# A change to a kernel

A Trainium2 kernel in raw Bass. Each change is traced through the code before it is run; then its result is given, and at the end why.

## The inputs

From the reference program:

~~~python
D_MODEL = 1024
BATCH = 1
SEQ = 1024
DEPTH = 1
RET_HEADS = 4
RET_DK = 128
RET_DV = 256
RET_CHUNK = 128
NSA_HEADS = 8
NSA_KV_GROUPS = 2
NSA_GROUP_HEADS = NSA_HEADS // NSA_KV_GROUPS
NSA_DK = 64
CMP_BLOCK = 32
CMP_STRIDE = 16
CMP_HIDDEN = 256
SEL_BLOCK = 64
SEL_TOPK = 8
WINDOW = 512
D_FF = 2816
CONV_W = 3
EPS = 1e-6
NEG = -1e30
FORCE = 1e9
IN_SIZES = (RET_HEADS * RET_DK, RET_HEADS * RET_DK, RET_HEADS * RET_DV, RET_HEADS * RET_DV,
            NSA_HEADS * NSA_DK,
            NSA_KV_GROUPS * NSA_DK, NSA_KV_GROUPS * NSA_DK, NSA_KV_GROUPS * NSA_DK,
            NSA_KV_GROUPS * NSA_DK, NSA_KV_GROUPS * NSA_DK, NSA_KV_GROUPS * NSA_DK,
            3 * NSA_HEADS, D_MODEL, D_MODEL)
N_IN = sum(IN_SIZES)
_first_inputs = first_inputs
_narrow_inputs = first_inputs
D_MIX = D_MODEL
D_RWKV = D_MIX // 2
D_S5 = D_MIX - D_RWKV
RWKV_HEAD = 64
N_RWKV_HEADS = D_RWKV // RWKV_HEAD
LORA_W = 64
LORA_A = 64
LORA_G = 128
S5_CH = 16
S5_STATE = 64
def setup_inputs(seed=0):
    out = dict(first_inputs(seed))
    for name, value in second_inputs(seed + 1).items():
        if name != "x":
            out[name + "_2"] = value
    return out
def setup_inputs(seed=0):
    import zlib
    import numpy as np
    out = dict(_drawn_inputs(seed))
    spreads = {}
    factors = {'cmp_b1_v': 3.581,
     'b_ada_2': 8.0,
     'rw_w2_2': 8.0,
     'rw_a0_2': 8.0,
     'rw_a2_2': 4.957,
     'rw_k_k_2': 23.07,
     'rw_k_a_2': 7.902,
     'rw_lnx_w_2': 32.166,
     'rw_lnx_b_2': 200.0,
     's5_a_re_2': 64.0,
     's5_a_im_2': 64.0,
     's5_log_dt_2': 64.0,
     's5_b_re_2': 64.0,
     's5_b_im_2': 64.0,
     's5_c_re_2': 64.0,
     's5_c_im_2': 64.0,
     's5_b_glu_2': 28.746,
     's5_gain_2': 24.631}
    for name, (base, spread) in spreads.items():
        noise = np.random.default_rng([zlib.crc32(name.encode()), seed]).standard_normal(out[name].shape)
        drawn = base * np.exp(spread * noise) if base else spread * noise
        out[name] = __import__('jax').numpy.asarray(drawn.astype(out[name].dtype))
    for name, factor in factors.items():
        out[name] = (out[name] * factor).astype(out[name].dtype)
    return out
~~~

## The kernel

This version passes the check below. Parts that the changes do not touch are left out, as marked.

~~~python
from contextlib import ExitStack, contextmanager
import numpy as np
import concourse.bass as bass
from concourse import mybir
P = 128
F32 = mybir.dt.float32
F32R = mybir.dt.float32r
ACT = mybir.ActivationFunctionType
ALU = mybir.AluOpType
AX = mybir.AxisListType.X
S = 1024
D = 1024
KD = D // P
NT = S // P
HALF = 512
NH = S // HALF
# ... lines 17 to 24 left out
NSA_H, NSA_G, NSA_D = 8, 2, 64
NC_PAD, N_CMP = 64, 63
# ... lines 27 to 49 left out
def phase(nc, mem, names, banks=(), keep=(), drop=()):
    with ExitStack() as ctx:
# ... lines 52 to 57 left out
        psum = {n: ctx.enter_context(nc.psum_tensor(f"{n}_{nc.next_id()}", shape, dt)) for n, shape, dt in banks}
# ... lines 59 to 94 left out
def gemm(nc, mem, name, n_units, k_tiles, weight, rhs, epilogue, extra="", norm=None, first=None, then=None, after=None, keep=(), drop=()):
# ... lines 96 to 98 left out
    names += "acc_read0 acc_read1 " + extra + (norm.SEMS if norm else "")
    banks = [(n, [P, NH, HALF], F32) for n in ("acc0", "acc1", "tot")[0:3 if norm else 2]]
# ... lines 101 to 106 left out
    with phase(nc, mem, names, banks, keep, drop) as (block, s, ps):
        acc = [ps["acc0"], ps["acc1"]]
        if norm:
            norm.programs(block, s, ps["tot"], NORM_AT)
# ... lines 111 to 119 left out
        def _(pool):
            for u in range(ready_units, last_unit):
# ... lines 122 to 130 left out
                if norm and u == norm.pool_unit:
                    norm.pool_part(pool)
# ... lines 133 to 135 left out
        def _(pe):
            for u in range(n_units):
# ... lines 138 to 142 left out
                ready = (lambda k: norm.ready(pe, k)) if norm and u == 0 else None
                three_pass(nc, acc[b], w_hi[b], w_lo[b], hi, lo, k_tiles, ready=ready).then_inc(s[f"products_done{b}"], 1)
        epilogue(block, s, acc, ps)
def pool_high(nc, out, x, one):
    return nc.gpsimd.tensor_tensor(out, x, one.unsqueeze(2).broadcast_to(x.shape), ALU.mult)
def three_pass(nc, acc, w_hi, w_lo, hi, lo, k_tiles, w_cols=slice(0, P), ready=None):
    last = None
    for k in range(k_tiles):
        if ready:
            ready(k)
        last = tile_products(nc, acc, w_hi, w_lo, hi, lo, k, k_tiles, w_cols)
    return last
def tile_products(nc, acc, w_hi, w_lo, hi, lo, k, k_tiles, w_cols=slice(0, P), halves=NH):
    for i, (w, x) in enumerate(((w_hi, hi), (w_hi, lo), (w_lo, hi))):
        for t in range(halves):
            last = nc.tensor.matmul(acc[:, t, :], w[:, k, w_cols], x[:, k, t * HALF:(t + 1) * HALF],
# ... lines 159 to 164 left out
PRM = {}
# ... lines 166 to 171 left out
ADA = 256
# ... lines 173 to 178 left out
START_SEMS = ("const_loaded ones_set gain_in x_in0 x_in1 x_in2 x_in3 x_in4 x_in5 x_in6 x_in7 rows_zero rows_loaded rows_turned prm_done "
              "squared inverted root_done diag_done start_step raw_turned raw_copied norm_turned mid_done hi_done lo_done ")
class FirstTiles:
# ... lines 182 to 228 left out
    def dve_part(self, dve, s, normed, rows_ps):
# ... lines 230 to 242 left out
        def middle(i):
            if i == 0:
                dve.wait_ge(s["gain_in"], 16)
            if i >= 2:
                dve.wait_ge(s["hi_done"], i - 1)
                dve.wait_ge(s["lo_done"], i - 1)
# ... lines 249 to 253 left out
        def low(i):
            c = slice(i * P, (i + 1) * P)
            dve.wait_ge(s["hi_done"], i + 1)
            nc.vector.tensor_tensor(env["lo"][:, :, c], self.mid[i % 2][:], env["hi"][:, :, c], ALU.subtract).then_inc(s["lo_done"], 1)
        for r in range(PRM_ROWS):
            nc.vector.memset(self.rows[r][:], 0.0).then_inc(s["rows_zero"], 1)
        nc.vector.memset(env["ones"][:], 1.0).then_inc(s["ones_set"], 1)
# ... lines 261 to 301 left out
RMS_SEMS = "squared0 squared1 summed total root_done diag_done root_turned row_done rstd_done norm_step hi_done lo_done first_low mid_done modulated "
def rms_programs(nc, mem, env, block, s, tot, name, at, tails, act_middle=None, ready_sums=None):
    xT, ones, ident = env["xT"], env["ones"], env["ident"]
# ... lines 305 to 342 left out
    def _(pe):
        if not ready_sums:
            pe.wait_ge(s["summed"], KD)
        for i in range(NT):
            last = nc.tensor.matmul(tot[:, 0, i:i + 1], sums[:, i * P:(i + 1) * P], ones[:, 0:1], start=True, stop=True)
# ... lines 348 to 357 left out
class SplitNorm:
# ... lines 359 to 362 left out
    def programs(self, block, s, tot, at, act_middle=None):
# ... lines 364 to 366 left out
        def tails(rstd, mid):
            self.mid = mid
            def act_tail(act):
                for k in range(KD):
                    act.wait_ge(s["mid_done"], k + 1)
                    if scale is not None:
                        nc.scalar.activation(mid[k % 2][:], mid[k % 2][:], ACT.Identity, bias=prm[:, shift + k:shift + k + 1],
# ... lines 374 to 376 left out
            def dve_tail(dve):
                for k in range(KD):
                    if k == 2:
                        self.first_low(dve)
                    if k >= 3:
                        dve.wait_ge(s["lo_done"], k - 2)
# ... lines 383 to 389 left out
    def first_low(self, dve):
        nc, hi, lo = self.nc, self.env["hi"], self.env["lo"]
        dve.wait_ge(self.s["hi_done"], 1)
        nc.vector.tensor_tensor(lo[:, 0, :], self.mid[0][:], hi[:, 0, :], ALU.subtract).then_inc(self.s["first_low"], 1)
        dve.wait_ge(self.s["first_low"], 1)
    def pool_part(self, pool):
        nc, hi, lo = self.nc, self.env["hi"], self.env["lo"]
        for k in range(1, KD):
            pool.wait_ge(self.s["hi_done"], k + 1)
            nc.gpsimd.tensor_tensor(lo[:, k, :], self.mid[k % 2][:], hi[:, k, :], ALU.subtract).then_inc(self.s["lo_done"], 1)
    def ready(self, pe, k):
        if k == 0:
            pe.wait_ge(self.s["first_low"], 1)
# ... lines 403 to 408 stand in the diff
        ones, ident = self.env["ones"], self.env["ident"]
        gain, scale, shift, name = self.gain, self.scale, self.shift, self.name
        compact = self.mem.at(f"{name}_compact", at + 12, [P, 2 * NT])
        diag = self.mem.at(f"{name}_diag", at, [P, 2 * NT, P])
        self.mid = mid = [self.mem.at(f"{name}_mid{b}", at + 16 + 4 * b, [P, S]) for b in range(2)]
        both_rstd, first_rstd = (x.rearrange("p h t -> p (h t)") for x in (tot, other))
        first, second = compact[:, 0:NT], compact[:, NT:2 * NT]
        self.s = s
        @block.tensor
        def _(pe):
            for j, sums in enumerate(self.sums):
                for i in range(NT):
                    last = nc.tensor.matmul(tot[:, 0, j * NT + i:j * NT + i + 1], sums[:, i * P:(i + 1) * P], ones[:, 0:1], start=True, stop=True)
            last.then_inc(s["total"], 1)
            for j, (first_tile, out) in enumerate(((NT, tot), (0, other))):
                for h in range(NH):
                    tile = first_tile + h * NT // 2
                    pe.wait_ge(s["diag_done"], (j * NH + h + 1) * NT // 2)
                    last = nc.tensor.matmul(out[:, h, :], ones[:], diag[:, tile:tile + NT // 2, :], start=True, stop=True)
                last.then_inc(s["rstd_done"], 1)
        @block.scalar
        def _(act):
# ... lines 431 to 435 left out
            for k in range(KD):
                act.wait_ge(s["mid_done"], k + 1)
                nc.scalar.activation(mid[k % 2][:], mid[k % 2][:], ACT.Identity, bias=prm[:, shift + k:shift + k + 1],
# ... lines 439 to 442 left out
        def _(dve):
# ... lines 444 to 449 left out
            for k in range(KD):
                if k == 2:
                    self.first_low(dve)
                if k >= 3:
                    dve.wait_ge(s["lo_done"], k - 2)
# ... lines 455 to 461 left out
def norm_out(nc, mem, env, name, gain, out, sums):
    xT, prm, ident, ones = env["xT"], env["prm"], env["ident"], env["ones"]
# ... lines 464 to 467 left out
    TURNS = 3
    banks = [("tot", [P, HALF], F32)] + [(f"turn{b}", [P, KD, P], F32) for b in range(TURNS)]
    with phase(nc, mem, "gains_ready total norm_step root_done stored turned0 turned1 turned2 read0 read1 read2 ", banks) as (block, s, ps):
        tot = ps["tot"]
        @block.tensor
        def _(pe):
            for i in range(NT):
                last = nc.tensor.matmul(tot[:, i:i + 1], sums[:, i * P:(i + 1) * P], ones[:, 0:1], start=True, stop=True)
# ... lines 476 to 517 left out
ADA_W = 4 * P
class Modulation:
    SEMS = "ada_in0 ada_in1 ada_step ada_part ada_summed ada_taken "
    def __init__(self, nc, mem, env, name, w_ada, first, count, raw_at, part_at):
        self.nc, self.prm, self.ones, self.w_ada, self.first, self.count = nc, env["prm"], env["ones"], w_ada, first, count
        self.raw = [mem.at(f"{name}_ada_raw{i}", a, [P, KD, ADA_W]) for i, a in enumerate(raw_at)]
        self.part = [mem.at(f"{name}_ada_part{i}", part_at + 2 * i, [P, ADA_W]) for i in range(2)]
    def load(self, sp, s, i):
        n, c = len(self.raw), self.first + i
        if i >= n:
            sp.wait_ge(s["ada_part"], i - n + 1)
        sp.dma_start(self.raw[i % n][:], self.w_ada[:, :, c * ADA_W:(c + 1) * ADA_W]).then_inc(s[f"ada_in{i % n}"], 16)
    def weigh(self, dve, s, i):
        nc, n = self.nc, len(self.raw)
        raw, part = self.raw[i % n], self.part[i % 2]
        factor = lambda k: self.prm[:, PRM["c_2"] + k:PRM["c_2"] + k + 1]
        dve.wait_ge(s[f"ada_in{i % n}"], 16 * (i // n + 1))
        if i >= 2:
            dve.wait_ge(s["ada_summed"], i - 1)
        steps = Steps(dve, s["ada_step"], (KD - 1) * i)
        steps.link(nc.vector.tensor_scalar(part[:], raw[:, 0, :], factor(0), None, ALU.mult))
        for k in range(1, KD):
            last = nc.vector.scalar_tensor_tensor(out=part[:], in0=raw[:, k, :], scalar=factor(k), in1=part[:], op0=ALU.mult, op1=ALU.add)
# ... lines 541 to 558 stand in the diff
    m_hi, m_lo = merged
    raw, w_hi, w_lo = mem.weights
    gates = [mem.at(f"outs_gate{i}", a, [P, S]) for i, a in enumerate((192, 196, 88, 92))]
    other = [mem.at(f"outs_other{b}", 56 + 4 * b, [P, S]) for b in range(2)]
    stage = [mem.at(f"outs_stage{b}", 64 + 4 * b, [P, S]) for b in range(2)]
    sq = mem.at("outs_sq", 202.5, [P, S])
    NG, K_NSA = len(gates), 4
    N = 2 * KD
    tiles_of = lambda u: K_NSA if u < KD else KD
    weight = lambda u: w_nsa(u) if u < KD else w_out(u - KD)
# ... lines 569 to 575 stand in the diff
            return u // 2 + u % 2
        @block.sync
        def _(sp):
            def load_gate(u):
                if u >= NG:
                    sp.wait_ge(s[f"acc_read{u % 2}"], (u - NG) // 2 + 1)
                sp.dma_start(gates[u % NG][:], projT[(GB + u) * P:(GB + u + 1) * P, :]).then_inc(s[f"gate_in{u % NG}"], 16)
            def load_other(u):
                if u >= 2:
                    sp.wait_ge(s["summed"], u - 1)
                sp.dma_start(other[u % 2][:], yaT[u * P:(u + 1) * P, :]).then_inc(s[f"other_in{u % 2}"], 16)
            load_gate(0)
            load_other(0)
            for u in range(1, N):
# ... lines 590 to 598 left out
                if 0 <= u - KD - 1 < mod.count:
                    mod.load(sp, s, u - KD - 1)
# ... lines 601 to 612 left out
        def _(pe):
            for u in range(N):
# ... lines 615 to 621 left out
                three_pass(nc, acc[b], w_hi[b], w_lo[b], x_hi, x_lo, n, ready=ready).then_inc(s[f"products_done{b}"], 1)
                if 0 <= u - KD - 1 < mod.count:
                    mod.column_sums(pe, s, u - KD - 1, ada)
# ... lines 625 to 651 left out
        def _(dve):
            tt = nc.vector.tensor_tensor
            def merge(u):
# ... lines 655 to 659 left out
                tt(halves(stage[b][:]), acc[b][:], halves(gates[u % NG][:]), ALU.mult).then_inc(s[f"acc_read{b}"], 1)
# ... lines 661 to 666 left out
            def add(u):
# ... lines 668 to 670 left out
                tt(x, x, acc[b][:], ALU.add).then_inc(s[f"acc_read{b}"], 1)
# ... lines 672 to 684 left out
            for u in range(KD):
                add(u)
                add_square(u)
                if 0 <= u - 2 < mod.count:
                    mod.take(dve, s, u - 2, ada)
                if u < mod.count:
                    mod.weigh(dve, s, u)
# ... lines 692 to 709 left out
def feed_forward(nc, mem, env, name, up, down, kind, norm, sums, spill, xsave, gate=None):
    xT, prm, ident, ones = env["xT"], env["prm"], env["ident"], env["ones"]
    gain, scale, shift = norm
# ... lines 713 to 754 left out
    with phase(nc, mem, names, [(f"bk{i}", [P, NH, HALF], F32) for i in range(4)]) as (block, s, ps):
        bank = lambda i: ps[f"bk{i // 2}"][:, i % 2, :]
        tot = ps["bk3"]
        rstd = tot[:].rearrange("p h t -> p (h t)")
        a0, b0 = ps["bk0"], ps["bk1"]
        bank_a, bank_b, bank_c = (lambda p, i=i: bank(4 * (p % 2) + i) for i in range(3))
# ... lines 761 to 764 left out
        def part(p, n, r):
# ... lines 766 to 848 left out
        def _(pool):
            def low(slot, source, count):
                pool.wait_ge(s[f"high{slot}"], count)
                nc.gpsimd.tensor_tensor(a_lo[:, slot], source, a_hi[:, slot], ALU.subtract).then_inc(s[f"low{slot}"], 1)
            low(A11_B11, part(0, 0, 0), 1)
            low(S4_B22, part(0, 1, 0), 1)
            low(A12_B21, part(0, 0, 1), 1)
            low(A22_T4, part(0, 1, 1), 1)
# ... lines 857 to 860 left out
            low(A11_B11, part(1, 0, 0), 2)
            low(A12_B21, part(1, 0, 1), 2)
            low(A22_T4, part(1, 1, 1), 2)
            low(A11_B11, part(2, 0, 0), 3)
            for p in range(2, FT):
                low(A12_B21, part(p, 0, 1), p + 1)
                if p < LAST:
                    low(A11_B11, part(p + 1, 0, 0), p + 2)
                low(A22_T4, part(p, 1, 1), p + 1)
        @block.tensor
        def _(pe):
            def norm_sums():
                for i in range(NT):
                    last = nc.tensor.matmul(tot[:, 0, i:i + 1], in_sums[:, i * P:(i + 1) * P], ones[:, 0:1], start=True, stop=True)
                last.then_inc(s["total"], 1)
                for half, made in enumerate(("diag_low", "diag_high")):
                    pe.wait_ge(s[made], 1 if half == 0 else NT // 2)
                    nc.tensor.matmul(tot[:, half, :], ones[:], diag[:, half * NT // 2:(half + 1) * NT // 2, :],
# ... lines 879 to 925 left out
            def p2(p):
                pe.wait_ge(s["low3"], p + 1)
                if p >= 3:
                    pe.wait_ge(s["c11_read"], p - 2)
                product(A12_B21, bank_b(p), True)
# ... lines 931 to 946 left out
            def down_product(i, n):
# ... lines 948 to 954 left out
                out = bank(4 * BANK_SET[q] + n)
# ... lines 956 to 959 left out
            def down_step(i):
                for n in range(4):
                    last = down_product(i, n)
                last.then_inc(s["uses_done"], 1)
            def down_end():
                for n in range(4):
                    for i in range(N_STEP - EDGE, N_STEP):
                        last = down_product(i, n)
                        if n == 3:
                            last.then_inc(s["uses_done"], 1)
                        elif i == N_STEP - 1:
                            last.then_inc(s["bank_done"], 1)
            norm_sums()
# ... lines 973 to 981 stand in the diff
                p4(p)
                p3(p)
            for n in ("c11_read", "c12_read", "c21_read"):
                pe.wait_ge(s[n], LAST - 1)
            for i in range(HF):
                down_step(i)
            for n in ("c11_read", "c12_read", "c21_read"):
                pe.wait_ge(s[n], LAST)
            for i in range(HF, N_STEP - EDGE):
                down_step(i)
            down_end()
        @block.scalar
        def _(act):
            def high(slot, source, count):
                nc.scalar.activation(a_hi[:, slot], source, ACT.Copy).then_inc(s[f"high{slot}"], 1)
            def first_high():
                act.wait_ge(s["raw_in0"], 32)
                high(A11_B11, part(0, 0, 0), 1)
                high(S4_B22, part(0, 1, 0), 1)
                high(A12_B21, part(0, 0, 1), 1)
                high(A22_T4, part(0, 1, 1), 1)
            def high_11(p):
# ... lines 1004 to 1008 left out
                high(A11_B11, part(p, 0, 0), p + 1)
# ... lines 1010 to 1012 left out
            def high_12(p):
                if p == 1:
                    act.wait_ge(s["first_done"], 1)
                else:
                    act.wait_ge(s["done3"], p - 1)
                high(A12_B21, part(p, 0, 1), p + 1)
            def high_22(p):
# ... lines 1020 to 1023 left out
                high(A22_T4, part(p, 1, 1), p + 1)
# ... lines 1025 to 1037 left out
            def copy_s1(p):
                act.wait_ge(s["done0"], p)
                if p >= 2:
                    act.wait_ge(s["c11_read"], p - 1)
                nc.scalar.activation(s1[:], bank_a(p), ACT.Copy).then_inc(s["s1_done"], 1)
# ... lines 1043 to 1091 left out
                    by = {} if g is None else dict(scale=prm[:, g + k:g + k + 1])
                    nc.scalar.activation(sq[i][n % 2][:], xT[:, k, half * HALF:(half + 1) * HALF], ACT.Square, **by).then_inc(s["square_done"], 1)
            act.wait_ge(s["norm_step"], 2)
            nc.scalar.activation(compact[:], compact[:], ACT.Sqrt).then_inc(s["root_done"], 1)
            act.wait_ge(s["root_done"], 1)
            for i in range(NT // 2, NT):
                nc.scalar.activation(diag[:, i, :], ident[:], ACT.Copy, scale=compact[:, i:i + 1]).then_inc(s["diag_high"], 1)
            first_high()
            for k in range(KD):
                act.wait_ge(s["mid_done"], k + 1)
                if scale is not None:
                    nc.scalar.activation(h[:, k, :], h[:, k, :], ACT.Identity, bias=prm[:, shift + k:shift + k + 1],
                                         scale=prm[:, scale + k:scale + k + 1]).then_inc(s["modulated"], 1)
                    act.wait_ge(s["modulated"], k + 1)
# ... lines 1106 to 1117 stand in the diff
            high_s4(1)
            activate(0)
            high_t(A22_T4, T4, "t4_made")
            high_12(2)
            copy_u3(1)
            high_sums(2)
            for p in range(1, FT):
                if p >= 2:
                    high_s4(p)
                    activate(p - 1)
                    copy_u2(p)
                    if p < LAST:
                        high_sums(p + 1)
                        high_12(p + 1)
# ... lines 1132 to 1135 left out
                if p < LAST:
                    high_s3(p + 1)
                    copy_s1(p + 1)
# ... lines 1139 to 1153 left out
        def _(dve):
# ... lines 1155 to 1180 left out
            def low_t(slot, t, count):
                dve.wait_ge(s["t_high"], count)
# ... lines 1183 to 1194 left out
            def make_s1_s2_s4(p):
# ... lines 1196 to 1199 left out
                steps.link(tt(a_sum[:, S1_T1], part(p, 1, 0), part(p, 1, 1), ALU.add))
                tt(a_sum[:, S2_T2], a_sum[:, S1_T1], part(p, 0, 0), ALU.subtract).then_inc(s["s12_made"], 1)
                dve.wait_ge(s["s12_made"], p)
                tt(s4[:], part(p, 0, 1), a_sum[:, S2_T2], ALU.subtract).then_inc(s["s4_made"], 1)
# ... lines 1204 to 1207 left out
            def make_s3(p):
                if p >= 2:
                    dve.wait_ge(s["done4"], p - 1)
                tt(a_sum[:, S3_T3], part(p, 0, 0), part(p, 1, 0), ALU.subtract).then_inc(s["s3_made"], 1)
# ... lines 1212 to 1235 left out
            def convolve(p):
# ... lines 1237 to 1249 left out
                bias = prm[:, PRM["conv_b"] + f:PRM["conv_b"] + f + 1]
                if p >= 2:
                    dve.wait_ge(s["gt_made"], p // 2)
                steps.link(nc.vector.tensor_scalar(out[:], a, w[2], bias, ALU.mult, ALU.add))
# ... lines 1254 to 1319 left out
            def add_down(q, n):
# ... lines 1321 to 1328 left out
                x, out = xT[:, k, half * HALF:(half + 1) * HALF], bank(4 * BANK_SET[q] + n)
# ... lines 1330 to 1409 left out
def projections_and_retention(nc, mem, env, w_in, projT, Y, s5d, N_, selT, ocmp, then, ins):
# ... lines 1411 to 1468 left out
    bias = mem.at("cmp_bias", 190, [P, NSA_H, NC_PAD])
# ... lines 1470 to 1472 left out
    before = mem.at("cmp_before", 196, [P, N_BLK, N_BLK])
# ... lines 1474 to 1491 left out
    banks = [("acc0", [P, NH, HALF], F32), ("acc1", [P, NH, HALF], F32), ("tot", [P, NH, HALF], F32), ("turn", [P, HALF], F32), ("s5", [P, HALF], F32)]
    with phase(nc, mem, names, banks, keep=("unit_stored0", "unit_stored1")) as (block, s, ps):
        acc = [ps["acc0"], ps["acc1"]]
# ... lines 1495 to 1518 left out
        def _(sp):
# ... lines 1520 to 1572 left out
            def load_tile(i):
# ... lines 1574 to 1582 left out
                sp.dma_start(bias[:], ins["k_cmpbias"][:, i]).then_inc(s["bias_in"], 16)
# ... lines 1584 to 1669 left out
        def _(pe):
# ... lines 1671 to 1818 left out
            def first_products(half, k):
                c = slice(half * HALF, (half + 1) * HALF)
                for b in range(2):
                    last = tile_products(nc, acc[b][:, half:half + 1, :], w_hi[b], w_lo[b], hi[:, :, c], lo[:, :, c], k, KD, halves=1)
# ... lines 1823 to 1825 left out
            for i in range(NT):
# ... lines 1827 to 1829 left out
                if i == 5:
                    for b in range(2):
                        pe.wait_ge(s[f"weight_split{b}"], 1)
                    pe.wait_ge(s["lo_done"], NT // 2)
# ... lines 1834 to 1839 left out
            pe.wait_ge(s["lo_done"], NT)
# ... lines 1841 to 1844 left out
            for u in range(2, N):
# ... lines 1846 to 1848 left out
                for k in range(KD):
                    last = tile_products(nc, acc[b], w_hi[b], w_lo[b], hi, lo, k, KD)
# ... lines 1851 to 1864 left out
        def _(act):
            def store(u):
# ... lines 1867 to 1871 left out
                nc.scalar.activation(stage[b][:, 0, :], acc[b][:, 0, :], ACT.Copy, **by).then_inc(s[f"acc_half{b}"], 1)
# ... lines 1873 to 1928 left out
            def hidden_act(j):
# ... lines 1930 to 1932 left out
                for i in range(2):
                    nc.scalar.activation(hid[:, i, :, 0:N_CMP], hid_ps[:, i, :, 0:N_CMP], ACT.Gelu_apprx_tanh,
                                         bias=prm[:, b1 + i:b1 + i + 1]).then_inc(s["hid_act_done"], 1)
# ... lines 1936 to 2006 left out
        def _(dve):
            steps = Steps(dve, s["vector_step"])
            def read_half(u):
# ... lines 2010 to 2014 left out
                if NQ <= PROJ_UNITS[u] < KCR:
                    nc.vector.tensor_scalar(stage[b][:, 1, :], acc[b][:, 1, :], NSA_D ** -0.5, None, ALU.mult).then_inc(s[f"acc_read{b}"], 1)
                else:
                    nc.vector.tensor_copy(stage[b][:, 1, :], acc[b][:, 1, :]).then_inc(s[f"acc_read{b}"], 1)
# ... lines 2019 to 2198 left out
            def s5_turns(known):
                top = lambda ri: turns[:, ri, :, known:known + 1].broadcast_to([P, GP, n])
                n = min(known, NCK - 1 - known)
                part = lambda ri, at: turns[:, ri, :, at:at + n]
# ... lines 2203 to 2205 left out
                last = complex_product(part(0, known + 1), part(1, known + 1), part(0, 1), part(1, 1), top(0), top(1), t0, t1)
# ... lines 2207 to 2237 left out
            def tile_softmax(i):
                dve.wait_ge(s["scores_done"], i + 1)
                dve.wait_ge(s["bias_in"], 16 * (i + 1))
                tt(e[:], sc, bias[:], ALU.add).then_inc(s["scores_taken"], 1)
# ... lines 2242 to 2353 left out
class SplitTiles:
# ... lines 2355 to 2357 left out
    def programs(self, block, s, tot, at):
# ... lines 2359 to 2365 left out
        def _(dve):
            for k in range(KD):
                dve.wait_ge(s["hi_done"], k + 1)
                nc.vector.tensor_tensor(lo[:, k, :], x(k), hi[:, k, :], ALU.subtract).then_inc(s["lo_done"], 1)
    def pool_part(self, pool):
        pass
    def ready(self, pe, k):
        pe.wait_ge(self.s["lo_done"], k + 1)
# ... lines 2374 to 2383 left out
class SplitTilesAndKeys(SplitTiles):
    SEMS = "hi_done lo_done keys_in keys_high keys_rest edges_in query_in query_step query_split second_in second_step second_split "
# ... lines 2386 to 2391 left out
    def programs(self, block, s, tot, at):
# ... lines 2393 to 2406 left out
        def _(act):
            act.wait_ge(s["lo_done"], KD)
# ... lines 2409 to 2449 left out
def nsa_attend(nc, mem, env, N, projT, selT, ocmp, then, ins):
# ... lines 2451 to 2459 left out
    banks = [(f"sc{b}", [P, S], F32) for b in range(2)] + [(f"{n}{b}", [P, HALF], F32) for n in ("pt", "ob") for b in range(2)]
# ... lines 2461 to 2464 left out
    GROUPS, before = [], []
# ... lines 2466 to 2472 left out
    with phase(nc, mem, names, banks, drop=left) as (block, s, ps):
# ... lines 2474 to 2573 left out
        def _(act):
            def exps(j):
# ... lines 2576 to 2581 left out
                nc.scalar.activation(prob[j % 4][:, 0:n], ps[f"sc{b}"][:, 0:n], ACT.Exp, bias=small[b][:, 0:1],
# ... lines 2583 to 2631 left out
def gated_epilogue(nc, mem, name, gate, store):
# ... lines 2633 to 2635 left out
    def epilogue(block, s, acc, ps):
# ... lines 2637 to 2648 left out
        def _(dve):
            def body(p, b):
# ... lines 2651 to 2653 left out
                nc.vector.tensor_tensor(halves(st[b][:]), acc[b][:], halves(gbuf[b][:]), ALU.mult).then_inc(s[f"acc_read{b}"], 1)
# ... lines 2655 to 2661 left out
RWKV_BANKS = [f"{n}{b}" for n in "XWPQ" for b in range(2)]
# ... lines 2663 to 2680 left out
def rwkv_bank_uses():
    at, count = {}, {b: 0 for b in RWKV_BANKS}
    def use(banks, *key):
        for b in banks.split():
            at[(b, *key)] = count[b]
            count[b] += 1
# ... lines 2687 to 2755 left out
def rwkv(nc, mem, env, zT, rw, ins, then, channel):
# ... lines 2757 to 2791 left out
    banks = [(n, [P, 2, HALF], F32) for n in "XWPQ"]
# ... lines 2793 to 2796 left out
    with phase(nc, mem, names, banks, drop=left) as (block, s, ps):
        X, W, PB, QB = (ps[n] for n in "XWPQ")
# ... lines 2799 to 2806 left out
        def _(sp):
# ... lines 2808 to 2825 left out
            channel.load(sp, s["channel_in"])
# ... lines 2827 to 2829 left out
        def _(pe):
# ... lines 2831 to 2876 left out
            def pair_products(f, g):
# ... lines 2878 to 2880 left out
                n, bank = ("Q", QB) if g % 2 else ("P", PB)
# ... lines 2882 to 2884 left out
                for m, (left, right) in enumerate(((a, kk), (k, kk), (a, r), (k, r))):
                    for j in range(2):
                        for q in range(2):
                            c = 4 * g + 2 * j + q
                            t = slice(c * L, (c + 1) * L)
                            for h in range(2):
                                last = nc.tensor.matmul(bank[rows[q], h, (2 * m + j) * L:(2 * m + j + 1) * L], left[rows[h], t], right[rows[h], t],
# ... lines 2892 to 2978 left out
            def transitions(f, n2):
                n, bank = ("Q", QB) if n2 else ("X", X)
                for q in range(2):
                    free(pe, f"{n}{q}", "gh", f, n2)
                for gs in range(2):
                    g = 2 * n2 + gs
                    for j in range(2):
                        c = [slice(((2 * kind + gs) * 2 + j) * L, ((2 * kind + gs) * 2 + j + 1) * L) for kind in range(2)]
                        for h in range(2):
                            x = 2 * h + j
                            for q in range(2):
                                nc.tensor.matmul(bank[rows[h], q, c[0]], XA[gs][rows[q], x, 0:L], nat[g][rows[q], j, 0, rows[h]],
                                                 start=True, stop=True, skip_group_check=True)
                            for q in range(2):
                                nc.tensor.matmul(bank[rows[h], q, c[1]], nat[g][rows[q], j, 0, rows[h]], XA[gs][rows[q], x, L:P],
                                                 start=True, stop=False, skip_group_check=True)
                                last = nc.tensor.matmul(bank[rows[h], q, c[1]], nat[g][rows[q], j, 1, rows[h]], nat[g][rows[q], j, 2, rows[h]],
# ... lines 2996 to 3130 left out
        def _(act):
            def decay(f):
                for t in range(NH):
                    written(act, f"W{t}", "decay", f)
                    nc.scalar.activation(sig[:, halves[t]], W[:, t, :], ACT.Sigmoid, bias=col("rw_w0_2", f)).then_inc(s[f"read_W{t}"], 1)
            def rate(f):
                for t in range(NH):
                    written(act, f"W{t}", "rate", f)
                    nc.scalar.activation(a[:, halves[t]], W[:, t, :], ACT.Sigmoid, bias=col("rw_a0_2", f)).then_inc(s[f"read_W{t}"], 1)
# ... lines 3140 to 3143 left out
            def mixed(f):
                for t in range(NH):
                    taken(act, f"W{t}", "rate", f)
                nc.scalar.activation(mix[:], a[:], ACT.Identity, bias=one_less[:, f:f + 1], scale=col("rw_k_a_2", f)).then_inc(s["mix_done"], 1)
# ... lines 3148 to 3194 left out
            def affine(f):
                for t in range(NH):
                    taken(act, f"W{t}", "spread", f)
                nc.scalar.activation(Y[f % 2][:], Y[f % 2][:], ACT.Identity, bias=col("rw_lnx_b_2", f), scale=col("rw_lnx_w_2", f)).then_inc(s["y_affine"], 1)
# ... lines 3199 to 3331 left out
        def _(dve):
# ... lines 3333 to 3369 left out
            def pair_masks(f, g):
                n, bank = ("Q", QB) if g % 2 else ("P", PB)
                for h in range(2):
                    written(dve, f"{n}{h}", "m", f, g)
                    tt(M[g][:, h], bank[:, h, :].rearrange("p (m j c) -> p m j c", m=4, j=2),
# ... lines 3375 to 3379 left out
            def kind_of(bank, kind):
                return bank[:, :, kind * 4 * L:(kind + 1) * 4 * L].rearrange("p q (c t) -> p c q t", t=L)
# ... lines 3382 to 3392 left out
            def transitions(f, n2):
                n, bank = ("Q", QB) if n2 else ("X", X)
# ... lines 3395 to 3398 left out
                st.do(tt(fold(GT), kind_of(bank, 0), fold(eyew), ALU.add))
                for q in range(2):
                    nc.vector.tensor_copy(fold(H)[:, :, q, :], kind_of(bank, 1)[:, :, q, :]).then_inc(s[f"read_{n}{q}"], 1)
# ... lines 3402 to 3528 left out
                st.do(tt(y[:, halves[t]], y[:, halves[t]], gate_w[:, halves[t]], ALU.mult))
            st.wait()
            for t in range(NH):
                written(dve, f"W{t}", "spread", T - 1)
                tt(y[:, halves[t]], y[:, halves[t]], W[:, t, :], ALU.mult).then_inc(s[f"read_W{t}"], 1)
                taken(dve, f"W{t}", "spread", T - 1)
                tt(y[:, halves[t]], y[:, halves[t]], gate_b[:, halves[t]], ALU.add).then_inc(s["y_last"], 1)
            for t in range(NH):
                dve.wait_ge(s["high"], T + t)
                tt(lo[:, T - 1, halves[t]], y[:, halves[t]], hi[:, T - 1, halves[t]], ALU.subtract).then_inc(s["low"], 1)
def second_mixer_out(nc, mem, env, weight, sums, xmid, gate, tiles, mod):
    xT, prm, hi, lo = env["xT"], env["prm"], env["hi"], env["lo"]
    raw, w_hi, w_lo = mem.weights
# ... lines 3542 to 3548 stand in the diff
        tiles.programs(block, s)
        @block.sync
        def _(sp):
            for u in range(1, KD):
                b = u % 2
                if u >= 3:
                    sp.wait_ge(s[f"weight_split{b}"], loads_of(u) - 1)
                sp.dma_start(raw[b][:], weight(u)).then_inc(s[f"weight_loaded{b}"], 16)
                if 0 <= u - FIRST_CHUNK - 1 < mod.count:
                    mod.load(sp, s, u - FIRST_CHUNK - 1)
        @block.gpsimd
        def _(pool):
            for u in range(1, KD):
# ... lines 3562 to 3569 left out
        def _(pe):
            for u in range(KD):
# ... lines 3572 to 3577 left out
                three_pass(nc, acc[b], w_hi[b], w_lo[b], hi, lo, KD, ready=ready).then_inc(s[f"products_done{b}"], 1)
                if 0 <= u - FIRST_CHUNK - 1 < mod.count:
                    mod.column_sums(pe, s, u - FIRST_CHUNK - 1, ada)
# ... lines 3581 to 3591 left out
        def _(dve):
            def add(u):
# ... lines 3594 to 3597 left out
                nc.vector.scalar_tensor_tensor(out=x, in0=acc[b][:], scalar=prm[:, gate + u:gate + u + 1], in1=x,
# ... lines 3599 to 3606 left out
            for u in range(KD):
                add(u)
                add_square(u)
                if 0 <= u - FIRST_CHUNK - 2 < mod.count:
                    mod.take(dve, s, u - FIRST_CHUNK - 2, ada)
                if 0 <= u - FIRST_CHUNK < mod.count:
                    mod.weigh(dve, s, u - FIRST_CHUNK)
def projections2_and_s5(nc, mem, env, w_in2, proj2T, uperm, yperm, xsave, gated, gate_rs, s5d, sums, rw, mod, ins):
# ... lines 3615 to 3650 left out
    norm = TwoNorms(nc, mem, env, "norm_mix2", gain=PRM["norm_final"], scale=ADA + 8, shift=ADA, sums=sums)
# ... lines 3652 to 3656 left out
    names += ("x_done rest_done x_saved turns_in vin_in decay_in u_in wc_in z_done v_read scanned states_done toep_zero banded y_done "
              "y_copied y_stored0 y_stored1 y_stored2 y_stored3 vector_step y_in0 y_in1 y_in2 y_in3 gelu_done z_high z_split gate_summed "
              "gate_total gate_inverse gate_root gate_turned gate_row gate_spread rs_copied rs_stored opened0 opened1 rw_consts ") + mod.SEMS
    banks = [("acc0", [P, NH, HALF], F32), ("acc1", [P, NH, HALF], F32), ("tot", [P, NH, HALF], F32), ("zy", [P, NH, HALF], F32)]
    with phase(nc, mem, names, banks, keep=("unit_stored1", "rs_stored")) as (block, s, ps):
        acc = [ps["acc0"], ps["acc1"]]
        zy = [ps[n][:, h, :].rearrange("p (q m) -> p q m", q=4) for n in ("zy", "tot") for h in range(NH)]
        norm.programs(block, s, ps["tot"], ps["zy"], NORM_AT)
        permuted = lambda b, h: stage[b][:].rearrange("p (j h m) -> p h m j", h=NH, j=STEP)[:, h]
        in_chunks = lambda b, h: acc[b][:, h, :].rearrange("p (m j) -> p m j", j=STEP)
        def unit_stored(eng, u):
            eng.wait_ge(s[f"unit_stored{u % 2}"], 16 * (u // 2 + 1))
        @block.sync
        def _(sp):
            for u in range(N):
                b, t = u % 2, units[u]
                if u >= 2:
                    sp.wait_ge(s[f"weight_split{b}"], u // 2)
                view = w_glu(u - GLU_SLOT) if is_gate(u) else w_in2[:, :, t * P:(t + 1) * P]
                sp.dma_start(raw[b][:, 0:tiles_of(u), :], view).then_inc(s[f"weight_loaded{b}"], 16)
                if Y_SLOT + 2 <= u < Y_SLOT + 2 + NG:
                    h = u - Y_SLOT - 2
                    if h == 0:
                        sp.wait_ge(s["states_done"], 2)
# ... lines 3681 to 3688 stand in the diff
                    sp.wait_ge(s["x_saved"], 16)
                    for i in range(NU):
                        unit_stored(sp, i)
                    for j in range(STEP):
                        sp.dma_start(u8[j * S5_C:(j + 1) * S5_C], uperm[:, j, :].rearrange("(g c) m -> c g m", c=S5_C)).then_inc(s["u_in"], 16)
                if u == N - 1:
                    sp.wait_ge(s["gelu_done"], NG)
                    load_rwkv_constants(sp, rw, ins, s["rw_consts"])
                    sp.wait_ge(s["rw_consts"], 16 * 8)
                if u == 12:
                    sp.wait_ge(s["z_done"], 8)
                    sp.dma_start(wc[:], s5d["wc"][:, :, :, 1:STEP + 1, :]).then_inc(s["wc_in"], 16)
                if u == Y_SLOT + 1:
                    sp.wait_ge(s["toep_zero"], 1)
# ... lines 3703 to 3706 left out
        def _(pool):
# ... lines 3708 to 3718 left out
            norm.pool_part(pool)
# ... lines 3720 to 3725 left out
        def _(pe):
            def chunk_inputs(gh):
                if gh == 0:
                    pe.wait_ge(s["ada_taken"], mod.count)
# ... lines 3730 to 3758 left out
            def gate_total():
                pe.wait_ge(s["gate_summed"], NG)
                for i in range(NT):
                    last = nc.tensor.matmul(tot[:, 0, i:i + 1], gsums[:, i * P:(i + 1) * P], env["ones"][:, 0:1], start=True, stop=True)
# ... lines 3763 to 3774 left out
            for k in range(KD):
                norm.ready(pe, k)
                for b in range(2):
                    last = tile_products(nc, acc[b], w_hi[b], w_lo[b], hi, lo, k, KD)
                    if k == KD - 1:
                        last.then_inc(s[f"products_done{b}"], 1)
            for u in range(2, N):
# ... lines 3782 to 3786 left out
                x_hi, x_lo = (z_hi, z_lo) if is_gate(u) else (hi, lo)
                for k in range(n):
                    last = tile_products(nc, acc[b], w_hi[b], w_lo[b], x_hi, x_lo, k, n)
                    if k == n - 1:
                        last.then_inc(s[f"products_done{b}"], 1)
                    if u == N - 1 and k == 4:
                        gate_total()
                    if u == N - 1 and k == n - 2:
                        gate_turn()
                    if u == N - 1 and k == n - 1:
                        gate_spread()
                    kind, i = group_slots.get((u, k), (None, None))
                    if kind == "z":
# ... lines 3800 to 3807 stand in the diff
            def store(u):
                b, p, t = u % 2, u // 2, units[u]
                act.wait_ge(s[f"products_done{b}"], p + 1)
                if u >= 2:
                    act.wait_ge(s[f"unit_stored{b}"], 16 * p)
                if u < NU:
                    nc.scalar.activation(permuted(b, 0), in_chunks(b, 0), ACT.Copy).then_inc(s[f"acc_half{b}"], 1)
                    dst = uperm.rearrange("r j m -> r (j m)")[u * P:(u + 1) * P, :]
                else:
                    if u == NU:
                        act.wait_ge(s["rest_done"], 1)
                    dst = opened.get(t, stage[b])[:]
                    nc.scalar.activation(dst.rearrange("p (h t) -> p h t", h=NH), acc[b][:], ACT.Identity,
# ... lines 3821 to 3838 left out
            def gate(u):
# ... lines 3840 to 3842 left out
                nc.scalar.activation(gout[b][:].rearrange("p (h t) -> p h t", h=NH), acc[b][:], ACT.Sigmoid, bias=prm[:, c:c + 1])\
# ... lines 3844 to 3883 left out
        def _(dve):
            steps = Steps(dve, s["vector_step"])
            tt, tot = nc.vector.tensor_tensor, ps["tot"]
            def read(u):
# ... lines 3888 to 3891 left out
                else:
                    x = acc[b][:].rearrange("p h t -> p (h t)")
# ... lines 3894 to 3939 left out
                dve.wait_ge(s[f"acc_read{b}"], p + 1)
                if g == 0:
                    tt(gsums[:], zz[:, g, :], zz[:, g, :], ALU.mult).then_inc(s["gate_summed"], 1)
                    dve.wait_ge(s["gate_summed"], 1)
                else:
                    steps.link(tt(sq[:], zz[:, g, :], zz[:, g, :], ALU.mult))
                    tt(gsums[:], gsums[:], sq[:], ALU.add).then_inc(s["gate_summed"], 1)
                    dve.wait_ge(s["gate_summed"], g + 1)
            def low_part(h):
                dve.wait_ge(s["z_high"], h + 1)
                tt(z_lo[:, h, :], zz[:, h, :], z_hi[:, h, :], ALU.subtract).then_inc(s["z_split"], 1)
            for u in range(N):
                if u > 0:
                    read_gate(u - 1) if is_gate(u - 1) else read(u - 1)
# ... lines 3954 to 3965 stand in the diff
                        turned_inputs(4 * (u - Z_SLOT) + i)
                if u == SCAN_SLOT:
                    scan()
                if SCAN_SLOT < u <= SCAN_SLOT + 2:
                    states(u - SCAN_SLOT - 1)
            dve.wait_ge(s["gate_total"], 1)
            nc.vector.tensor_scalar(compact[:], ps["tot"][:, 0, 0:NT], 1.0 / HALF, EPS, ALU.mult, ALU.add).then_inc(s["gate_inverse"], 1)
            dve.wait_ge(s["gate_inverse"], 1)
            nc.vector.reciprocal(compact[:], compact[:]).then_inc(s["gate_inverse"], 1)
            read(N - 1)
class GatedTiles:
    SEMS = "hi_done lo_done x_back0 x_back1 gated_scaled "
    def __init__(self, nc, mem, env, gated, gate_rs, xsave):
# ... lines 3979 to 3981 left out
    def load(self, sp, sem):
        sp.dma_start(self.zz[:], self.gated).then_inc(sem, 16)
        sp.dma_start(self.rs[:], self.gate_rs).then_inc(sem, 16)
    def programs(self, block, s):
# ... lines 3986 to 3995 left out
        def _(dve):
            for k in range(4):
# ... lines 3998 to 4001 left out
                nc.vector.tensor_tensor(lo[:, 4 + k, :], zz[:, k, :], hi[:, 4 + k, :], ALU.subtract).then_inc(s["lo_done"], 1)
    def ready(self, pe, k):
        if k >= 4:
            pe.wait_ge(self.s["lo_done"], k - 3)
def constants():
# ... lines 4007 to 4022 left out
    tail = np.stack([t.astype(f), np.ones(S, f)])
# ... lines 4024 to 4063 left out
def build(nc, ins, out):
    mem = Memory(nc)
    env = dict(
# ... lines 4067 to 4069 left out
        ones=mem.at("ones", 35, [P, P]),
# ... lines 4071 to 4073 left out
    mem.one = env["ones"][:, 0:1]
# ... lines 4075 to 4098 left out
    gemm(nc, mem, "ret_out", KD, KD, columns(ins["w_ret_o"], KD), h,
         gated_epilogue(nc, mem, "ret_out", projT[GA * P:(GA + KD) * P, :], store=yaT), norm=keys, first=1,
# ... lines 4101 to 4135 left out
~~~

## The check

Each version is built for the chip and then run in the instruction-level simulator with its race detector on. The run must end, and the outputs must be finite and agree with the reference within bounds. A version can fail by a data race, a semaphore race, a deadlock, NaN or inf, wrong values, a read of memory that it has not written, or a refusal by the build. The simulator fills memory that was never written with NaN and refuses most reads of bytes that still belong to an earlier tile.

## Change 1, to the kernel above

~~~diff
--- before.py
+++ after.py
@@ -403,6 +403,7 @@
         else:
             pe.wait_ge(self.s["lo_done"], k)
 class TwoNorms(SplitNorm):
+    LAST_LOW = KD - 1
     SEMS = "total root_done diag_done rstd_done norm_step hi_done lo_done first_low mid_done modulated "
     def programs(self, block, s, tot, other, at):
         nc, prm, xT, hi = self.nc, self.env["prm"], self.env["xT"], self.env["hi"]
@@ -541,18 +542,18 @@
             if k < KD - 1:
                 steps.link(last)
         last.then_inc(s["ada_part"], 1)
-    def column_sums(self, pe, s, i, bank):
+    def column_sums(self, pe, s, i, banks):
         pe.wait_ge(s["ada_part"], i + 1)
-        if i > 0:
-            pe.wait_ge(s["ada_taken"], i)
+        if i >= 2:
+            pe.wait_ge(s["ada_taken"], i - 1)
         for j in range(ADA_W // P):
-            last = self.nc.tensor.matmul(bank[:, j:j + 1], self.part[i % 2][:, j * P:(j + 1) * P], self.ones[:, 0:1], start=True, stop=True)
+            last = self.nc.tensor.matmul(banks[:, i % 2, j:j + 1], self.part[i % 2][:, j * P:(j + 1) * P], self.ones[:, 0:1], start=True, stop=True)
         last.then_inc(s["ada_summed"], 1)
-    def take(self, dve, s, i, bank):
+    def take(self, dve, s, i, banks):
         n, c = ADA_W // P, self.first + i
         out, bias = (self.prm[:, a + n * c:a + n * c + n] for a in (ADA, PRM["b_ada_2"]))
         dve.wait_ge(s["ada_summed"], i + 1)
-        self.nc.vector.scalar_tensor_tensor(out=out, in0=bank[:, 0:n], scalar=1.0 if n * c // KD in (1, 4) else 0.0, in1=bias,
+        self.nc.vector.scalar_tensor_tensor(out=out, in0=banks[:, i % 2, 0:n], scalar=1.0 if n * c // KD in (1, 4) else 0.0, in1=bias,
                                             op0=ALU.add, op1=ALU.add).then_inc(s["ada_taken"], 1)
 def attention_and_mixer_out(nc, mem, env, projT, yaT, w_nsa, w_out, merged, sums, xmid, mod):
     xT, prm, hi, lo = env["xT"], env["prm"], env["hi"], env["lo"]
@@ -569,7 +570,7 @@
     halves = lambda x: x.rearrange("p (h t) -> p h t", h=NH)
     names = both("weight_loaded weight_high weight_split products_done acc_read other_in")
     names += "gate_in0 gate_in1 gate_in2 gate_in3 gate_on summed high low square_done sum_done x_kept c_done " + mod.SEMS
-    banks = [(f"acc{b}", [P, NH, HALF], F32) for b in range(2)] + [("ada", [P, HALF], F32)]
+    banks = [(f"acc{b}", [P, NH, HALF], F32) for b in range(2)] + [("ada", [P, 2, HALF], F32)]
     with phase(nc, mem, names, banks) as (block, s, ps):
         acc, ada = [ps["acc0"], ps["acc1"]], ps["ada"]
         def loads_of(u):
@@ -973,9 +974,12 @@
             first_pair()
             p1(1)
             for p in range(1, FT):
+                if p == 1:
+                    p2(p)
                 p5(p)
                 p6(p)
-                p2(p)
+                if p > 1:
+                    p2(p)
                 p7(p)
                 if p < LAST:
                     p1(p + 1)
@@ -1106,12 +1110,12 @@
                 nc.scalar.activation(b_hi[:, halves(k), k % 4, :], h[:, k, :].rearrange("p (h t) -> p h t", h=NH), ACT.Copy).then_inc(s["b_high"], 1)
             high_11(1)
             high_t(S1_T1, T1, "t1_made")
+            high_12(1)
             high_sums(1)
             high_t(S2_T2, T2, "t2_made")
+            copy_s1(1)
             high_t(S3_T3, T3, "t3_made")
-            high_12(1)
             high_s3(1)
-            copy_s1(1)
             high_11(2)
             high_22(1)
             copy_u2(1)
@@ -3542,7 +3546,7 @@
     sq = mem.at("mix2_sq", 202.5, [P, S])
     FIRST_CHUNK = 2
     names = both("weight_loaded weight_high weight_split products_done acc_read") + "square_done sum_done x_kept " + tiles.SEMS + mod.SEMS
-    banks = [(f"acc{b}", [P, NH, HALF], F32) for b in range(2)] + [("ada", [P, HALF], F32)]
+    banks = [(f"acc{b}", [P, NH, HALF], F32) for b in range(2)] + [("ada", [P, 2, HALF], F32)]
     with phase(nc, mem, names, banks) as (block, s, ps):
         acc, ada = [ps["acc0"], ps["acc1"]], ps["ada"]
         loads_of = lambda u: u // 2 + u % 2
@@ -3681,8 +3685,11 @@
                     for o in range(2):
                         sp.wait_ge(s[f"y_stored{(2 * h + o) % 4}"], 16 * STEP * (h // 2 + 1))
                     sp.dma_start(yin[h][:], yperm[h * P:(h + 1) * P]).then_inc(s[f"y_in{h}"], 16)
-                if u in (2, 4):
-                    mod.load(sp, s, u // 2 - 1)
+                if u == 2:
+                    mod.load(sp, s, 0)
+                if u == 4:
+                    sp.wait_ge(s["lo_done"], norm.LAST_LOW)
+                    mod.load(sp, s, 1)
                 if u == 1:
                     sp.dma_start(turns[:], s5d["tab"][:, 0:2]).then_inc(s["turns_in"], 16)
                 if u == 7:
@@ -3800,8 +3807,8 @@
                         chunk_inputs(i)
                     elif kind == "y":
                         chunk_outputs(i)
-                if u in (4, 6):
-                    mod.column_sums(pe, s, u // 2 - 2, tot[:, 0, :])
+                if u in (5, 6):
+                    mod.column_sums(pe, s, u - 5, tot)
         @block.scalar
         def _(act):
             rows = yperm.rearrange("(g o c) j m -> o j c g m", o=2, c=S5_C)
@@ -3954,12 +3961,11 @@
                 if Y_SLOT + 2 <= u < Y_SLOT + 4:
                     low_part(2 * (u - Y_SLOT - 2))
                     low_part(2 * (u - Y_SLOT - 2) + 1)
-                if u in (5, 7):
-                    mod.take(dve, s, (u - 5) // 2, tot[:, 0, :])
-                if u in (4, 6):
-                    mod.weigh(dve, s, u // 2 - 2)
+                if u in (4, 5):
+                    mod.weigh(dve, s, u - 4)
                 if u == Z_SLOT:
-                    dve.wait_ge(s["ada_summed"], mod.count)
+                    for i in range(mod.count):
+                        mod.take(dve, s, i, tot)
                     steps.do(nc.vector.memset(V[:, :, :, 0:1], 0.0))
                 if Z_SLOT <= u < Z_SLOT + 2:
                     for i in range(4):
~~~

### Trace

1. The hunks in order.
 - `TwoNorms` gains the class attribute `LAST_LOW = KD - 1`, which is 7.
 - `column_sums` and `take` now get a two-bank tile and index `banks[:, i % 2, ...]`. The wait on `ada_taken` becomes `i - 1` for `i >= 2`.
 - `attention_and_mixer_out`: `ada` grows from `[P, HALF]` to `[P, 2, HALF]`.
 - `feed_forward`, PE: `p2(1)` moves ahead of `p5(1)` and `p6(1)`.
 - `feed_forward`, ACT: `high_12(1)` moves ahead of `high_sums(1)`, and `copy_s1(1)` ahead of the T3 `high_t`.
 - `second_mixer_out`: `ada` grows the same way.
 - `projections2_and_s5`, SP: chunk 1's load also waits for `lo_done` 7.
 - `projections2_and_s5`, PE: column sums move from units 4, 6 to 5, 6, on both halves of `tot`.
 - `projections2_and_s5`, DVE: `weigh` moves from u 4, 6 to 4, 5, and both takes move to `Z_SLOT`.

2. PSUM space. The two `ada` phases hold acc0 (2 banks), acc1 (2) and ada (2). One half is 512 × 4 = 2048 bytes, exactly one bank. The total is 6 of the 8 banks that the Trainium skill gives per partition. `projections2_and_s5` allocates nothing new: acc0, acc1, tot and zy already fill 8. Every matmul writes one column inside one bank, with start and stop both true, so no partial sum is open for a clear to damage.

3. The two-bank rotation in attention. Could PE overwrite a half not yet taken?
 - i=0 writes half 0 and i=1 writes half 1, neither with a wait on `ada_taken`.
 - i=2 writes half 0 after `ada_taken >= 1`, so take(0) has finished its read.
 - i=3 waits for 2, which covers take(1), the last reader of half 1. A later i=5 waits for 4, which is take(3) on half 1.
 - While take(i) reads half i%2, PE can write only the other half, because i+2 waits for i+1 takes. The two halves are different banks, so there is no bank conflict.

4. The `part` buffers in that rotation. `weigh(i)` rewrites `part[i % 2]` after `ada_summed >= i - 1`, meaning sums i-2 are done. `column_sums(i)` waits for `ada_part >= i + 1`. Both hold as before. Only PE increments `ada_summed` and only DVE increments `ada_taken`, so no wait can be met by a foreign increment. The PE wait became weaker, so it adds no cycle. Mixer_out uses the same methods with `u - FIRST_CHUNK` and closes alike.

5. Operands of `take`. `in0=banks[:, i % 2, 0:n]` is one PSUM input and `bias` is in SBUF, which keeps within the skill's limit of one PSUM tensor input for a VectorE instruction. In `projections2_and_s5`, `tot` is 3-D both on PE (`tot[:, 0, i:i + 1]`) and on DVE (`tt, tot = nc.vector.tensor_tensor, ps["tot"]`), so the index is legal in both places.

6. The SP wait on `lo_done` 7. Can it be reached?
 - `pool_part` runs `for k in range(1, KD)` with one increment each: 7.
 - k=0 goes to `first_low` instead. `ready` at k=7 waits for exactly 7, so the count agrees.
 - Pool's increments need `hi_done` from ACT and `mid_done` from DVE. None of the printed lines makes these wait for SP beyond u=4, and weights for units 0 to 4 are already issued.
 - The norm is `TwoNorms`, so `norm.LAST_LOW` exists. Closed.

7. The chunk loads and weights. `load(1)` is issued at SP u=4. If only one raw buffer exists it waits for `ada_part` 1, which DVE gives at u=4 after `read(3)`; unit 3's weights were issued earlier. `weigh(1)` at DVE u=5 follows `read(4)`, and unit 4's weights are also issued before that load. Steps start at 0 and 7, and each weigh links 1 + 6 = 7 times, so the counter agrees. `part[1]` is now first written one unit earlier; its address comes from omitted lines, so any alias cannot be tested.

8. The column sums on `tot`. PE after unit 5 waits for `ada_part` 1 and writes half 0; after unit 6 it waits for 2 and writes half 1. Is half 1 still read as `both_rstd`? The norm's products are a DVE matter ahead of `weigh(0)` on the in-order DVE queue. PE has also passed `norm.ready(pe, 7)`, whose `lo_done` 7 follows the last mid through ACT and Pool. Half 1 is therefore free. Two sums use two halves, so no `ada_taken` wait is needed between them.

9. The takes at `Z_SLOT`. `zy[2]` and `zy[3]` are the halves of `tot`, so chunk products could overwrite untaken sums. `chunk_inputs(0)` has `pe.wait_ge(s["ada_taken"], mod.count)` and PE is in order, which closes that. The removed `ada_summed` wait before `memset(V...)` is replaced by those inside the takes, the last one being the same value.

10. Can that become a cycle? DVE reaches the takes after `read(Z_SLOT - 1)`, which needs unit `Z_SLOT - 1` products. A cycle needs `chunk_inputs(0)` on PE ahead of the last products of unit `Z_SLOT - 1`, or ahead of `column_sums(1)`, which comes after unit 6 and gives the `ada_summed` 2 that take(1) waits for. `group_slots` and `Z_SLOT` are in omitted lines. The printed facts fit chunks in unit `Z_SLOT`: `turned_inputs` consumes four per DVE slot starting there, and `u_in` is loaded only by SP at u=7. No cycle is shown. The taken columns of `prm` are also written later; no printed line of this phase reads them.

11. `p2(1)` earlier. It waits for `low3 >= 2`, from Pool's `low(A12_B21, part(1, 0, 1), 2)`, which needs ACT's `high_12(1)`.
 - `high_12(1)` waits for `first_done` 1, the end of the first pair, which PE has issued before.
 - ACT gets there after `high_11(1)` and the T1 `high_t`, neither of which has a printed dependency on `p5(1)`.
 - It writes `bank_b(1)` = `bank(5)`, half 1 of bk2. The norm uses bk3, and `a0, b0` are bk0, bk1. No printed earlier user of bank 5 exists.
 - The bodies of `p5` and `p6` are omitted; bank_a is bank 4 and bank_c is bank 6, separate banks.

12. ACT order. `high_12(1)` still follows `high_11(1)`, so the raw data wait stays ahead of it, and slot 3's old reader is covered by `first_done`. `copy_s1(1)` waits for `done0 >= 1`, from `p1(1)`, which needs A11 highs and lows but not T3. Is there a cycle through T3? T lows are on DVE (`low_t`), while no printed Pool call up to A11 waits for T3. The T1, T2, T3 sequence keeps its `t_high` counts. `copy_s1` reads bank 4 while PE may write bank 5: different banks. Whether `s1` shares bytes with a T tile is in omitted lines.

13. Weighing. Every printed count balances: 7 lows, two sums on two halves, takes one rotation behind. The riskiest new access is PE's write to `tot` half 1 with takes deferred to `Z_SLOT`; it is closed by the `ada_taken` wait in `chunk_inputs(0)`. The residual risks are the unseen slot table and unseen addresses. The forecast is a pass.

Verdict before the run: it passes the check (chance of passing: 82 in 100).

### Result

The version passed the check. It also gave the right result on a Trainium2 chip.

## Why change 1 passed

A near version failed with a data race:

~~~text
PsumBankConflict: PSUM bank conflict (core 0): DVE READ(ada_12688) and the earlier PE WRITE(ada_12688) both use PSUM bank 4, partitions 0-31, and nothing orders them: the earlier instruction is PE instruction #5600 and engine DVE is only synchronized with PE instructions through #5596.
Prior Instruction I-13211 :  PE Matmult out=[dt.float32@ada_12688_set+7:[[512, 128], [1, 1]]] in=[dt.float32@ones_52_set:[[128, 128], [1, 1]], dt.float32@mix_ada_part1_12646_set+384:[[512, 128], [1, 128]]] start_tensor_calc=True stop_tensor_calc=True tile_size=(128, 128) tile_position=(0, 0)  update:S[ada_summed_12684]++1
[cut]
~~~

From that version to this one (the hunks that bear on the fault; 2 others are left out):

~~~diff
--- before.py
+++ after.py
@@ -543,15 +543,16 @@
                 steps.link(last)
         last.then_inc(s["ada_part"], 1)
-    def column_sums(self, pe, s, i, bank):
+    def column_sums(self, pe, s, i, banks):
         pe.wait_ge(s["ada_part"], i + 1)
+        if i >= 2:
+            pe.wait_ge(s["ada_taken"], i - 1)
         for j in range(ADA_W // P):
-            c = ADA_W // P * i + j
-            last = self.nc.tensor.matmul(bank[:, c:c + 1], self.part[i % 2][:, j * P:(j + 1) * P], self.ones[:, 0:1], start=True, stop=True)
+            last = self.nc.tensor.matmul(banks[:, i % 2, j:j + 1], self.part[i % 2][:, j * P:(j + 1) * P], self.ones[:, 0:1], start=True, stop=True)
         last.then_inc(s["ada_summed"], 1)
-    def take(self, dve, s, i, bank):
+    def take(self, dve, s, i, banks):
         n, c = ADA_W // P, self.first + i
         out, bias = (self.prm[:, a + n * c:a + n * c + n] for a in (ADA, PRM["b_ada_2"]))
         dve.wait_ge(s["ada_summed"], i + 1)
-        self.nc.vector.scalar_tensor_tensor(out=out, in0=bank[:, n * i:n * i + n], scalar=1.0 if n * c // KD in (1, 4) else 0.0, in1=bias,
+        self.nc.vector.scalar_tensor_tensor(out=out, in0=banks[:, i % 2, 0:n], scalar=1.0 if n * c // KD in (1, 4) else 0.0, in1=bias,
                                             op0=ALU.add, op1=ALU.add).then_inc(s["ada_taken"], 1)
 def attention_and_mixer_out(nc, mem, env, projT, yaT, w_nsa, w_out, merged, sums, xmid, mod):
@@ -570,5 +571,5 @@
     names = both("weight_loaded weight_high weight_split products_done acc_read other_in")
     names += "gate_in0 gate_in1 gate_in2 gate_in3 gate_on summed high low square_done sum_done x_kept c_done " + mod.SEMS
-    banks = [(f"acc{b}", [P, NH, HALF], F32) for b in range(2)] + [("ada", [P, HALF], F32)]
+    banks = [(f"acc{b}", [P, NH, HALF], F32) for b in range(2)] + [("ada", [P, 2, HALF], F32)]
     with phase(nc, mem, names, banks) as (block, s, ps):
         acc, ada = [ps["acc0"], ps["acc1"]], ps["ada"]
@@ -3546,5 +3547,5 @@
     FIRST_CHUNK = 2
     names = both("weight_loaded weight_high weight_split products_done acc_read") + "square_done sum_done x_kept " + tiles.SEMS + mod.SEMS
-    banks = [(f"acc{b}", [P, NH, HALF], F32) for b in range(2)] + [("ada", [P, HALF], F32)]
+    banks = [(f"acc{b}", [P, NH, HALF], F32) for b in range(2)] + [("ada", [P, 2, HALF], F32)]
     with phase(nc, mem, names, banks) as (block, s, ps):
         acc, ada = [ps["acc0"], ps["acc1"]], ps["ada"]
~~~

The place that could most easily break is the `ada` tile, where PE may write the column sums of chunk 1 while DVE takes chunk 0. Two lines keep it right. `banks[:, i % 2, j:j + 1]` puts consecutive chunks in different halves, each 512 fp32 values, exactly one 2 KiB bank. `pe.wait_ge(s["ada_taken"], i - 1)` for `i >= 2` holds PE until the half's previous reader has finished.

The near version's `column_sums` had no `ada_taken` wait and wrote column `ADA_W // P * i + j` of one bank. Its message names `ada+7` from `mix_ada_part1` at `+384`: j is 3, and 4·1 + 3 = 7, so i is 1. PE instruction 5600 ends those four matmuls and DVE was synchronized only through 5596. The reader is `take` of chunk 0, whose wait `ada_summed >= 1` does not cover chunk 1; every later `take` waits for at least 2, which does. The columns are disjoint but the bank is shared.

The deciding rule is the PSUM page's: guard by bank and quadrant, not by address. The message applies it, and the page measures such overlap as a chip error. Both `ada` phases have this structure; the message names `mix_ada_part1`, but the call that gives a `Modulation` the name `mix` is left out, so the printed lines do not say which one it hit. The passing version ran clean in the simulator and gave the right result on a chip.

The trace in hindsight. The forecast was right. Step 3 decided it: chunk i+2 waits for i+1 takes, so while `take(i)` reads, PE can write only the other half; the recount for i=2, 3 and 5 gives waits for 1, 2 and 4. Step 2's recount of 6 banks holds.

Step 13 ranked `tot` half 1 as riskiest, while the near run failed in `ada`, which step 3 had closed.

Steps 7, 10, 11 and 12 rested partly on left-out lines: the address of `part`, `group_slots` and `Z_SLOT`, the bodies of `p5` and `p6`, and the bytes of `s1`. The pass settles those doubts for the simulator.

To carry over. When a change loosens a wait so that PE may write the next result while VectorE takes the last one, check that the two lie in different PSUM banks, since disjoint columns of one bank still conflict. Then check that the remaining wait covers the reader of the bank being reused.
